# A change to a kernel

A Trainium2 kernel in raw Bass. Each change is traced through the code before it is run; then its result is given, and at the end why.

## The inputs

From the reference program:

~~~python
D_MODEL = 1024
BATCH = 1
SEQ = 256
DEPTH = 2
GRID_W = 64
CTX_LEN = 256
EPS = 1e-6
N_HEADS = 8
HEAD_DIM = 64
V_DIM = 2 * HEAD_DIM
QK_W = N_HEADS * 2 * HEAD_DIM
ATTN_W = N_HEADS * V_DIM
ROPE_HALF = HEAD_DIM // 2
ROPE_BASE = 10000.0
Q_BLOCK = 128
POOL_SIZES = (2, 4, 8, 16)
N_POOL_GROUPS = 4
POOL_W = D_MODEL
POOL_G = POOL_W // N_POOL_GROUPS
CONV_W = D_MODEL
CONV_K = 3
N_BRANCH = 3
N_MOD = 6
N_KEYS = 128
N_EXPERTS = N_KEYS * N_KEYS
PEER_HEADS = 8
PEER_TOPK = 16
PEER_QDIM = 256
PEER_HALF = PEER_QDIM // 2
PEER_CHUNK = 128
Q_OFF = 0
K_OFF = Q_OFF + QK_W
V_OFF = K_OFF + QK_W
POOL_OFF = V_OFF + ATTN_W
CIN_OFF = POOL_OFF + POOL_W
CB_OFF = CIN_OFF + CONV_W
CC_OFF = CB_OFF + CONV_W
GATE_OFF = CC_OFF + CONV_W
IN_W = GATE_OFF + N_BRANCH * D_MODEL
PLE_DIM = 256
MIX_WIDTH = D_MODEL
RET_HEAD_DIM = 128
RET_HEADS = (MIX_WIDTH // 2) // RET_HEAD_DIM
RET_WIDTH = RET_HEADS * RET_HEAD_DIM
MOBA_HEAD_DIM = 128
MOBA_WIDTH = MOBA_HEADS * MOBA_HEAD_DIM
def setup_inputs(seed=0):
    out = dict(first_inputs(seed))
    for name, value in second_inputs(seed + 1).items():
        if name != "x":
            out[name + "_2"] = value
    return out
def setup_inputs(seed=0):
    import zlib
    import numpy as np
    out = dict(_drawn_inputs(seed))
    spreads = {}
    factors = {'q_norm_g': 5.734,
     'k_norm_g': 5.631,
     'lam_vecs': 2.861,
     'attn_norm_g': 4.069,
     'pool_scale': 3.441,
     'norm_g_2': 2.954,
     'ret_norm_g_2': 6.261,
     'q_norm_g_2': 8.0,
     'k_norm_g_2': 8.0,
     'ple_norm_g_2': 15.82}
    for name, (base, spread) in spreads.items():
        noise = np.random.default_rng([zlib.crc32(name.encode()), seed]).standard_normal(out[name].shape)
        drawn = base * np.exp(spread * noise) if base else spread * noise
        out[name] = __import__('jax').numpy.asarray(drawn.astype(out[name].dtype))
    for name, factor in factors.items():
        out[name] = (out[name] * factor).astype(out[name].dtype)
    return out
~~~

## The kernel

This version passes the check below. Parts that the changes do not touch are left out, as marked.

~~~python
import itertools
import math
from contextlib import ExitStack
import numpy as np
import concourse.bass as bass
from concourse import mybir
F32 = mybir.dt.float32
U32 = mybir.dt.uint32
ALU = mybir.AluOpType
ACT = mybir.ActivationFunctionType
AX_X = mybir.AxisListType.X
P = 128
BANK = 512
D = 1024
KC = D // P
SEQ = 256
NT = 2
N_HEADS, HEAD_DIM = 8, 64
# ... lines 19 to 21 left out
K_OFF, V_OFF, POOL_OFF, CIN_OFF, GATE_OFF = 1024, 2048, 3072, 4096, 7168
# ... lines 23 to 37 left out
AHEAD_GATES, AHEAD_BLOCKS = 4, 6
# ... lines 39 to 52 left out
    def inc(self, ins, *key):
        self.n += self.step
        ins.then_inc(self.sem, self.step)
        if key:
            self.counts.put(key, self.n)
        return self.n
# ... lines 59 to 65 left out
    def inc(self, ins, *key):
        self.last = self.ops.inc(ins, *key)
# ... lines 68 to 71 left out
    def wait_ge(self, of, *key):
        signal = of.ops if isinstance(of, Lane) else of
        self.until(signal, signal.counts.at(key))
# ... lines 75 to 79 left out
    def mark(self, *key):
        self.ops.counts.put(key, max(self.ops.n, 1))
# ... lines 82 to 96 left out
class Kernel:
# ... lines 98 to 107 left out
        self.w_in = [signal(f"weights_landed{s}", 16) for s in range(4)]
# ... lines 109 to 135 left out
        self.xT = sb("xT", KC, BANK)
        self.w = [sb(f"w{s}", KC * BANK) for s in range(2)]
        self.big = sb("big", 4, 4 * D)
        self.merged = sb("merged", 4, D)
        self.bb = sb("bb", 16 * 256)
# ... lines 141 to 144 left out
        self.ident = sb("ident", P)
        self.rope = sb("rope", 2, 4, 32)
        self.small = sb("small", 640)
# ... lines 148 to 150 left out
        self.ps = ctx.enter_context(nc.psum_tensor("ps", [P, 8, BANK], F32))
# ... lines 152 to 154 left out
        self.mcol = self.small[:, 320:384]
    def side_lanes(self):
        return [e.beside() for e in (self.pe, self.act, self.dve, self.pool, self.sp)]
    def ba(self, tile):
        return self.big[:, tile, 3 * D:4 * D]
# ... lines 160 to 167 left out
        for dst, src in parts[:-1]:
# ... lines 169 to 171 left out
    def wk(self, s, kc=KC):
        return self.w[s][:, 0:kc * BANK].rearrange("p (k n) -> p k n", k=kc)
# ... lines 174 to 182 left out
    def linear_pe(self, pe, name, lhs, tiles, chunks, out, kc=KC, rows=P, flip=0, guard=None, beside=None):
        nb = len(tiles)
        for c in range(chunks):
            s = c % 2
            pe.wait_ge(self.w_in[s], "w", name, c)
            for i, tile in enumerate(tiles):
                b = (c + flip) % 2 * nb + i
                if c > 1:
                    pe.wait_ge(out, name, "out", c - 2, i)
                if guard:
                    guard(c, i)
                for k in range(kc):
                    ins = pe.e.matmul(self.ps[0:rows, b, :], lhs(k, tile), self.wk(s, kc)[:, k, :], start=k == 0, stop=k == kc - 1)
                pe.inc(ins, name, "mm", c, i)
            if beside:
                beside(c)
    def transposed_pe(self, pe, name, src, n_tiles, banks=8, ready=None):
# ... lines 200 to 221 left out
    def norm_act(self, act, name, tiles):
        junk = self.tmp[:, 0:2, :].rearrange("p a b -> p (a b)")
        for i, tile in enumerate(tiles):
            act.inc(act.x.activation(junk, self.h[:, tile, :], ACT.Square, accum_out=self.small[:, 8 + i:9 + i]))
        act.mark(name, "squares")
    def norm_pool(self, pool, name, n, col=8):
        s = self.small[:, col:col + n]
        pool.wait_ge(self.dve, name, "mean")
        pool.inc(pool.e.tensor_tensor(s, s, self.minus_half.broadcast_to((P, n)), ALU.pow), name, "rstd")
    def norm_dve(self, dve, name, tiles, dst, slots, modulated):
        n = len(tiles)
        gain = None
        if slots is not None:
            gain, shift = self.bc[:, slots[0], :], self.bc[:, slots[2], :]
# ... lines 236 to 244 left out
        for i, tile in enumerate(tiles):
            rstd = self.small[:, 8 + i:9 + i]
# ... lines 247 to 259 left out
    def expert_gain_dve(self, dve, name):
        gain, scale, _ = self.expert_rows()
        for i in range(3):
            dve.wait_ge(self.row_in[3 + i], "row", name, i)
        dve.inc(dve.x.scalar_tensor_tensor(out=gain, in0=scale, scalar=1.0, in1=gain, op0=ALU.add, op1=ALU.mult))
    def expert_norm_act(self, act, l, tile):
        act.wait_ge(self.dve, f"mix{l}", "added", tile)
        act.inc(act.x.activation(self.merged[:, tile, :], self.h[:, tile, :], ACT.Square, accum_out=self.small[:, 8 + tile:9 + tile]), f"norm2{l}0", "squares", tile)
# ... lines 268 to 270 left out
        pool.inc(pool.e.tensor_tensor(s, s, self.minus_half, ALU.pow), name, "rstd", tile)
    def expert_norm_dve(self, dve, name, tile):
        s, out = self.small[:, 8 + tile:9 + tile], self.merged[:, tile, :]
        gain, _, shift = self.expert_rows()
        dve.wait_ge(self.act, name, "squares", tile)
        dve.inc(dve.x.tensor_scalar(s, s, 1.0 / D, EPS, ALU.mult, ALU.add), name, "mean", tile)
        dve.wait_ge(self.pool, name, "rstd", tile)
        dve.inc(dve.x.scalar_tensor_tensor(out=out, in0=self.h[:, tile, :], scalar=s, in1=gain, op0=ALU.mult, op1=ALU.mult))
# ... lines 279 to 286 left out
        for dst, src in [(self.rope[:, :, :, :], d["rope"]), (self.small[:, 312:316], d["mask"])]:
# ... lines 288 to 313 left out
    def mod_pe(self, pe, n):
        cT, slot, bank = self.small[:, 32:48], self.mod_slot[n], 6 + n % 2
        w = self.wk(slot)
        pe.wait_ge(self.w_in[slot], "w", "mod", n)
        if n >= 2:
            pe.wait_ge(self.act, "mod column" if (n - 2) % 12 < 4 else "mod copied", n - 2)
        for k in range(KC):
            for g in range(4):
                pe.e.matmul(self.ps[32 * g:32 * g + 2, bank, 0:P], cT[:, 2 * k:2 * k + 2], w[:, k, g * P:(g + 1) * P], start=k == 0, stop=False)
        for g in range(4):
            m = 4 * n + g
            ins = pe.e.matmul(self.ps[32 * g:32 * g + 2, bank, 0:P], self.ident[0:96, m:m + 1].broadcast_to((96, 2)), self.mrow[0:96, 0:P],
                              start=False, stop=True)
        pe.inc(ins, "mod", n)
        if 0 < n % 12 < 4:
            self.mod_turn_pe(pe, n - 1)
# ... lines 330 to 332 left out
        ins = pe.e.matmul(self.ps[:, 6 + n % 2, P:P + 8], self.mrow[0:98, self.mod_place(n)], picked, start=True, stop=True)
        pe.inc(ins, "mod turned", n)
    def mod_out_act(self, act, n):
        l, c, at = n // 12, n % 12, self.mod_place(n)
        act.wait_ge(self.pe, "mod", n)
        if n >= 3:
            if (n - 3) % 12 < 4:
                act.wait_ge(self.pe, "mod turned", n - 3)
            else:
                act.wait_ge(self.mods_out[n % 3], "mods", n - 3)
        act.inc(act.e.copy(self.mrow[0:98, at], self.ps[0:98, 6 + n % 2, 0:P]), "mod copied", n)
        if 0 < c < 4:
            self.mod_column_act(act, n - 1)
        elif c >= 4:
            act.wait_ge(act, "mod copied", n)
            for g in range(4):
                stored = act.e.dma_start(self.d["mods"][l][:, c * BANK + g * P:c * BANK + (g + 1) * P], self.mrow[32 * g:32 * g + 2, at])
                self.mods_out[n % 3].inc(stored, *(("mods", n) if g == 3 else ()))
# ... lines 351 to 354 left out
    def mod_columns_dve(self, dve, l):
        scale = self.mcol[:, 32 * l + 16:32 * l + 32].rearrange("p (k s) -> p k s", s=2)
        gain = self.small[:, 416 + 8 * l:424 + 8 * l].unsqueeze(2).broadcast_to((P, KC, 2))
        dve.wait_ge(self.bmod_in, "b_mod")
        dve.wait_ge(self.act, "mod column", 12 * l + 3)
        dve.inc(dve.x.scalar_tensor_tensor(out=scale, in0=scale, scalar=1.0, in1=gain, op0=ALU.add, op1=ALU.mult), "mod gain", l)
    def rstd_dve(self, dve, name, tiles, dst):
        n = len(tiles)
        s = self.small[:, 8:8 + n]
        dve.wait_ge(self.act, name, "squares")
        dve.inc(dve.x.tensor_scalar(s, s, 1.0 / D, EPS, ALU.mult, ALU.add), name, "mean")
        dve.wait_ge(self.pool, name, "rstd")
        for i, tile in enumerate(tiles):
            dve.inc(dve.x.tensor_scalar(dst(i), self.h[:, tile, :], self.small[:, 8 + i:9 + i], None, ALU.mult), name, "scaled", i)
    def modulated_pe(self, pe, name, src, n):
        for k in range(KC):
            for t in range(n):
                if not k:
                    pe.wait_ge(self.dve, name, "scaled", t)
                ins = pe.e.transpose(self.ps[:, k, t * P:(t + 1) * P], src(t)[:, k * P:(k + 1) * P], self.ident[:, :])
            pe.inc(ins, name, "turn", k)
    def modulated(self, lane, name, l, streams, dst):
        for k in range(lane is self.dve, KC, 2):
            lane.wait_ge(self.pe, name, "turn", k)
            lane.wait_ge(self.dve, "mod gain", l)
            for i, s in enumerate(streams):
                at = 32 * l + 2 * k + s
                shift, gain = self.mcol[:, at:at + 1], self.mcol[:, at + 16:at + 17]
                out, src = dst[:, k, i * SEQ:(i + 1) * SEQ], self.ps[:, k, i * SEQ:(i + 1) * SEQ]
                if lane is self.act:
                    lane.inc(lane.e.activation(out, src, ACT.Identity, scale=gain, bias=shift))
                else:
                    lane.inc(lane.e.tensor_scalar(out, src, gain, shift, ALU.mult, ALU.add))
        lane.mark(name, "modulated", lane.name)
# ... lines 389 to 403 left out
            dve.inc(dve.x.tensor_scalar(self.ba(tile), self.h[:, tile, :], self.small[:, 8 + tile:9 + tile], None, ALU.mult), name, "scaled", tile)
# ... lines 405 to 410 left out
                pe.wait_ge(self.dve, f"norm0{stream}", "scaled", tile)
# ... lines 412 to 414 left out
    def first_modulated(self, lane, stream, ks):
        for k in ks:
# ... lines 417 to 421 left out
            shift, gain = self.mcol[:, at:at + 1], self.mcol[:, at + 16:at + 17]
            out = self.xT[:, k, stream * SEQ:(stream + 1) * SEQ]
            src = self.ps[:, self.first_bank(stream, k), k % 2 * SEQ:(k % 2 + 1) * SEQ]
# ... lines 425 to 429 left out
    def first_lhs(self, pe):
        def lhs(k, tile):
            pe.wait_ge(self.first_lane(k), f"norm0{tile // 2}", "modulated", k)
            return self.lhs(k, tile)
        return lhs
    def modulated_ready(self, pe, name):
        pe.wait_ge(self.act, name, "modulated", "act")
        pe.wait_ge(self.dve, name, "modulated", "dve")
# ... lines 438 to 494 left out
    def lhs(self, k, tile):
        return self.xT[:, k, tile * P:(tile + 1) * P]
# ... lines 497 to 502 left out
    def project_act(self, act, name, tiles, first, chunks, flip=0, beside=None):
        nb = len(tiles)
        for c in range(chunks):
            for i, tile in enumerate(tiles):
                at = (first(tile) + c) * BANK
                act.wait_ge(self.pe, name, "mm", c, i)
                act.inc(act.e.copy(self.big[:, tile, at:at + BANK], self.ps[:, (c + flip) % 2 * nb + i, :]), name, "out", c, i)
            if beside:
                beside(c)
    def kv_chunk(self, tile):
        return 2 if tile < 2 else 4
# ... lines 514 to 563 left out
    def gated_sp(self, sp, l, branch, product, beside=None):
# ... lines 565 to 582 left out
    def gated_pe(self, pe, l, branch, tiles, product, beside=None):
# ... lines 584 to 618 left out
    def gated_act(self, act, l, branch, tiles, product, beside=None):
# ... lines 620 to 630 left out
    def gated_dve(self, dve, l, branch, tiles, product, first, scale_row=None, beside=None):
        name, n = ("gated", l, branch), len(tiles)
        for c in range(2):
            cols = slice(c * BANK, (c + 1) * BANK)
            for i, tile in enumerate(tiles):
# ... lines 636 to 640 left out
                src = self.big[:, tile, cols]
                if product:
                    src = self.ps[:, 4 + i, :]
# ... lines 644 to 704 left out
    def att_pe(self, pe, l):
        units, key = self.att_units(), ("att", l)
        nu, total = len(units), len(units) * N_HEADS // 2
        def turn(pair, s):
# ... lines 709 to 711 left out
            for i in range(2):
                for tl in range(4 if i else 2):
                    src = self.k_at(tl) if i else self.big[:, tl, 0:D]
# ... lines 715 to 754 left out
    def att_act(self, act, l):
        units, key = self.att_units(), ("att", l)
        nu, total = len(units), len(units) * N_HEADS // 2
        scale = HEAD_DIM ** -0.5
# ... lines 759 to 766 left out
        def exponentials(n):
# ... lines 768 to 771 left out
            for i in range(2):
                act.inc(act.e.activation(st["e"][:, i, :], self.ps[:, b + i, :], ACT.Exp, bias=st["m"][:, i:i + 1],
                                         scale=scale, accum_out=st["m"][:, 2 + i:3 + i]))
# ... lines 775 to 794 left out
    def att_dve(self, dve, l):
        units = self.att_units()
        nu = len(units)
        bank = lambda n: 2 * ((n + 2) % 4)
        scale = HEAD_DIM ** -0.5
# ... lines 800 to 843 left out
            dve.wait_ge(self.pool, "att norm", l, tile, "rstd")
# ... lines 845 to 850 left out
            pool.inc(pool.e.tensor_tensor(ss, ss, self.minus_half.broadcast_to((P, 8)), ALU.pow), "att norm", l, tile, "rstd")
# ... lines 852 to 855 left out
        act.inc(act.x.activation(junk, self.h[:, tile, :], ACT.Square, accum_out=self.small[:, 8 + tile:9 + tile]), name, "squares", tile)
    def tile_mean_dve(self, dve, name, tile):
        s = self.small[:, 8 + tile:9 + tile]
        dve.wait_ge(self.act, name, "squares", tile)
        dve.inc(dve.x.tensor_scalar(s, s, 1.0 / D, EPS, ALU.mult, ALU.add), name, "mean", tile)
    def norm_row(self, name, tile):
        return self.merged[:, 0 if name in ("norm2nd0", "x2T0") else tile, :]
    def tile_rstd_pool(self, pool, name, tile):
        s = self.small[:, 8 + tile:9 + tile]
        pool.wait_ge(self.dve, name, "mean", tile)
        pool.inc(pool.e.tensor_tensor(s, s, self.minus_half, ALU.pow), name, "rstd", tile)
    def tile_normed_dve(self, dve, name, tile, gain=None):
        s, out, h = self.small[:, 8 + tile:9 + tile], self.norm_row(name, tile), self.h[:, tile, :]
        dve.wait_ge(self.pool, name, "rstd", tile)
# ... lines 870 to 879 left out
            pe.inc(ins, name, "turn", 2 * tile + half)
    def tile_turned_act(self, act, name, tile):
        for half in range(2):
            act.wait_ge(self.pe, name, "turn", 2 * tile + half)
# ... lines 884 to 889 left out
        pe.inc(ins, name, "mm", c, tile)
# ... lines 891 to 929 left out
    def layer0_pe(self, pe):
# ... lines 931 to 937 left out
        lhs = self.first_lhs(pe)
# ... lines 939 to 945 left out
        pe.wait_ge(self.dve, "norm01", "modulated", KC - 1)
# ... lines 947 to 974 left out
            pe.inc(ins, f"mT{l}", "turn", 2 * tile + half)
    def mix_product_pe(self, pe, l, tile, c):
        pe.wait_ge(self.w_in[c], "w", f"mix{l}", c)
# ... lines 978 to 982 left out
        pe.inc(ins, f"mix{l}", "mm", c, tile)
    def mix_pe(self, pe, l):
        name = ("gated", l, 0)
        self.after(pe, ("att", l))
        for tile in range(2):
            for c in range(2):
                pe.wait_ge(self.w_in[c], "w", name, "gate", c)
# ... lines 990 to 1000 left out
    def layer0_act(self, act):
# ... lines 1002 to 1019 left out
        for c in range(2):
            for i in range(2):
                act.wait_ge(self.pe, "q0", "mm", c, i)
                act.inc(act.e.copy(self.big[:, i, c * BANK:(c + 1) * BANK], self.ps[:, c * 2 + i, :]), "q0", "out", c, i)
                between_q(c, i)
        act.wait_ge(self.dve, "norm01", "modulated", KC - 1)
# ... lines 1026 to 1041 left out
            act.wait_ge(self.pe, f"mT{l}", "turn", 2 * tile + half)
# ... lines 1043 to 1090 left out
    def mix_residual_dve(self, dve, l, tile, c):
        cols = slice(c * BANK, (c + 1) * BANK)
        hh, t = self.h[:, tile, cols], self.tmp[:, tile, :]
        dve.wait_ge(self.pe, f"mix{l}", "mm", c, tile)
# ... lines 1095 to 1119 left out
    def layer1_sp(self, sp):
# ... lines 1121 to 1139 left out
        sp.wait_ge(self.act, "norm11", "squares")
# ... lines 1141 to 1167 left out
    def band1_pe(self, pe):
# ... lines 1169 to 1171 left out
        pe.wait_ge(self.act, "kv1", "out", 3, 1)
        pe.wait_ge(self.act, "mod copied", 20)
        for cc in (2, 3, 6, 7, 4, 5, 0, 1):
            for j in range(2):
                ins = pe.e.matmul(self.ps[:, cc, 0:SEQ], self.ba(j)[:, cc * P:(cc + 1) * P], band[:, j, cc // 2, :], start=j == 0, stop=j == 1)
            pe.inc(ins, "band", 1, "mm", cc)
    def pool1_product_pe(self, pe, c):
        pooledT, pw = self.bb[:, :].rearrange("p (k t) -> p k t", k=KC), self.pool_w(0)
        for i in range(2):
            for g in range(2):
                for k in range(2):
# ... lines 1183 to 1193 stand in the diff
        pe.wait_ge(self.act, "band", 1, "out", 1)
        self.mod_pe(pe, 21)
        self.pool1_product_pe(pe, 0)
        self.mod_pe(pe, 22)
        self.pool1_product_pe(pe, 1)
        self.mod_pe(pe, 23)
        self.end(pe, "pooled1")
        self.after(pe, "pooled1")
        self.att_pe(pe, 1)
        self.end(pe, ("att", 1))
# ... lines 1204 to 1213 stand in the diff
            act.wait_ge(self.pe, "band", 1, "mm", cc)
            act.inc(act.e.copy(pooledT[:, cc, 0:SEQ], self.ps[:, cc, 0:SEQ]), "band", 1, "out", cc)
        for c in range(3):
            self.mod_out_act(act, 21 + c)
# ... lines 1218 to 1222 left out
    def gate1_dve(self, dve, g):
        sg = self.gate_rows(g % 2)
        dve.wait_ge(self.gate_in[g % 2], "ahead gate in", g)
# ... lines 1226 to 1233 stand in the diff
        for tile in range(2):
            self.heads_norm_dve(dve, 1, tile, self.tmp2)
        for tile in range(2):
            dve.wait_ge(self.act, "kv1", "out", 1, tile)
# ... lines 1238 to 1247 left out
        dve.wait_ge(self.row_in[3], "row", "pool scale", 1)
        for c in range(2):
            self.gate1_dve(dve, 2 + c)
            sg, scale = self.gate_rows(c), self.pool_scale1()[:, c * BANK:(c + 1) * BANK]
            dve.inc(dve.x.tensor_tensor(sg, sg, scale.unsqueeze(1).broadcast_to((P, 2, BANK)), ALU.mult))
# ... lines 1253 to 1259 left out
        self.end(dve, "pooled1")
        self.after(dve, "pooled1")
        self.att_dve(dve, 1)
# ... lines 1263 to 1269 stand in the diff
        self.end(pool, ("att", 1))
        self.att_norm_pool(pool, 1)
# ... lines 1272 to 1274 left out
    def ahead_w(self):
        return self.wk(0), self.w[1][:, 0:3 * D].rearrange("p (k g n) -> p k g n", k=KC, g=3)
    def ahead_prep_sp(self, sp):
        sp.wait_ge(self.pe, "peer00", "scores", STEPS - 1)
        rows = [self.d["norm2_g"][0:1, :], self.mod_row(0, 1, 3)(1), self.mod_row(0, 1, 3)(0)]
        for i, row in enumerate(rows):
            self.load_row(sp, 1 + i, row, "norm201", i, dst=self.bb[:, i * D:(i + 1) * D])
# ... lines 1282 to 1285 left out
    def ahead_prep_pe(self, pe, turn):
        if turn:
            pe.wait_ge(self.act, "norm10", "half modulated", "act")
            pe.wait_ge(self.dve, "norm10", "half modulated", "dve")
        for k in range(4 * turn, 4 * turn + 4):
            for t in range(2):
                if not k:
                    pe.wait_ge(self.dve, "norm10", "scaled", t)
                first = k % 2 * SEQ + t * P
                ins = pe.e.transpose(self.ps[:, 2 + k // 2 % 2, first:first + P], self.ahead_row(t)[:, k * P:(k + 1) * P], self.ident[:, :])
            if k % 2:
                pe.inc(ins, "norm10", "turn", k // 2)
    def ahead_modulated(self, lane, turn):
        lane.wait_ge(self.dve, "mod gain", 1)
        side = 0 if lane is self.act else 1
        lane.wait_ge(self.pe, "norm10", "turn", 2 * turn + side)
        for k in (4 * turn + 2 * side, 4 * turn + 2 * side + 1):
            at = 32 + 2 * k
            shift, gain = self.mcol[:, at:at + 1], self.mcol[:, at + 16:at + 17]
# ... lines 1305 to 1313 left out
    def ahead_sp(self, sp):
        proj_w, conv_w = self.ahead_w()
        for turn in range(KC):
# ... lines 1317 to 1320 left out
        for g in range(AHEAD_BLOCKS):
            yield self.ahead_at(KC + g, 0)
            branch, c = 2 - g // 2, g % 2
            src = self.w_cols(1, GATE_OFF + branch * D + c * BANK) if g < AHEAD_GATES else self.columns("conv_out_w", 1, c)
# ... lines 1325 to 1331 left out
    def ahead_gate_pe(self, pe):
        for g in range(AHEAD_BLOCKS):
            xT = self.aheadT() if g < AHEAD_GATES else self.ahead_convT()
            yield self.ahead_at(KC + g, 0)
            pe.wait_ge(self.w_in[g % 2], "w", "ahead gate", g)
# ... lines 1337 to 1368 left out
    def ahead_pe(self, pe):
        xT, place = self.aheadT(), self.ahead_place()
        proj_w, conv_w = self.ahead_w()
        for turn in range(KC):
            yield self.ahead_at(turn, 0)
            pe.wait_ge(self.w_in[0], "w", "ahead proj", turn)
            if turn:
                pe.wait_ge(self.dve, "ahead", "convolved", turn - 1)
            else:
                self.modulated_ready(pe, "norm10")
                pe.wait_ge(self.act, "peer01", "q out", 15)
# ... lines 1380 to 1384 left out
            pe.wait_ge(self.w_in[1], "w", "ahead conv", turn)
# ... lines 1386 to 1396 left out
        for turn in range(KC):
# ... lines 1398 to 1419 left out
        for turn in range(KC):
# ... lines 1421 to 1433 left out
        plan, at, n = {"emptied": []}, first, 0
# ... lines 1435 to 1441 left out
        at, length, _ = self.plans[name][stage]
# ... lines 1443 to 1446 left out
        use = self.plans[name][stage][2] + n
# ... lines 1448 to 1458 left out
    def side_linear_pe(self, pe, name, stage, chunks, lhs, slots=(0, 1), first=0, n_all=None):
        n_all = n_all or 2 * chunks
        for c in range(chunks):
            s = slots[c % 2]
            for i in range(2):
                n = first + 2 * c + i
                for k in range(KC):
                    if k % 2 == 0:
                        yield self.slot(name, stage, (n + k / KC) / n_all)
                    if k == 0:
                        pe.wait_ge(self.w_in[s], "w", name, stage, c)
# ... lines 1470 to 1489 left out
    def side_gated_pe(self, pe, name, stage, product, lhs, turned, ready=None):
        parts = 2 if product else 1
        for c in range(2):
            s = {None: c, "conv": 0, "pool": 1}[product]
            for i in range(2):
                n = 2 * parts * c + i
                for k in range(KC):
                    if k % 2 == 0:
                        yield self.slot(name, stage, (n + k / KC) / (4 * parts))
                    if k == 0:
                        pe.wait_ge(self.w_in[s], "w", name, stage, "gate", c)
# ... lines 1501 to 1503 left out
            for i in range(2 if product else 0):
# ... lines 1505 to 1508 left out
                if product == "conv":
                    for k in range(KC):
                        if k % 2 == 0:
                            yield self.slot(name, stage, (n + k / KC) / 8)
                        if k == 0:
                            pe.wait_ge(self.w_in[1], "w", name, stage, "product", c)
# ... lines 1515 to 1539 left out
    def side_gated_dve(self, dve, name, stage, product, sg, merged, src, first, scale_row=None):
# ... lines 1541 to 1657 left out
    def ctx_pe(self, pe):
        name, v = "ctx", self.ctx_views()
        lhs = lambda k, i: v["xT"][:, k, i * P:(i + 1) * P]
# ... lines 1661 to 1735 left out
    def ctx_norm_dve(self, dve):
        name = "norm201"
        gain, scale, shift = [self.bb[:, i * D:(i + 1) * D] for i in range(3)]
        for i in range(3):
            dve.wait_ge(self.row_in[1 + i], "row", name, i)
        dve.inc(dve.x.scalar_tensor_tensor(out=gain, in0=scale, scalar=1.0, in1=gain, op0=ALU.add, op1=ALU.mult))
# ... lines 1742 to 1778 left out
        dve.inc(dve.x.tensor_scalar(v["gain"], v["gain"], HEAD_DIM ** -0.5, None, ALU.mult))
# ... lines 1780 to 1783 left out
            dve.inc(dve.x.tensor_tensor(q(n), q(n), v["gain"].unsqueeze(1).broadcast_to((P, 8, 64)), ALU.mult))
# ... lines 1785 to 1833 left out
    def ctx_att_act(self, act):
        name, v = "ctx", self.ctx_views()
        bank = lambda u: self.side_bank(name, "att", 3 * (u // 2) + 1 + u % 2)
# ... lines 1837 to 1844 left out
        for u in range(16):
# ... lines 1846 to 1856 left out
            for a in range(2):
                act.inc(act.e.activation(v["e"][i][:, a, :], self.ps[:, bank(u), a * SEQ:(a + 1) * SEQ], ACT.Exp, bias=v["m"][i][:, a:a + 1],
                                         accum_out=v["m"][i][:, 2 + a:3 + a]))
# ... lines 1860 to 1867 left out
    def ctx_att_dve(self, dve):
# ... lines 1869 to 1891 left out
        for n in range(4):
            yield self.slot(name, "gate0", 0.3, 4)
            dve.wait_ge(self.pool, name, "o rstd")
            dve.inc(dve.x.tensor_tensor(o(n), o(n), ss[:, 4 * n:4 * n + 4].unsqueeze(2).broadcast_to((P, 4, P)), ALU.mult))
            dve.inc(dve.x.tensor_tensor(o(n), o(n), v["att_gain"].unsqueeze(1).broadcast_to((P, 4, P)), ALU.mult))
    def peer_views(self):
# ... lines 1898 to 1901 left out
        v = dict(cand=flat[:, 0:256], cand2=flat[:, 256:512], hot=flat[:, 512:1024].rearrange("p (i k j) -> p i k j", i=2, k=TOPK),
# ... lines 1903 to 1910 left out
                 xT=self.tmp2[:, :, :].rearrange("p a b -> p (a b)").rearrange("p (k t) -> p k t", k=KC),
# ... lines 1912 to 1929 left out
        for at in range(len(order)):
# ... lines 1931 to 1941 left out
    def taken_emptied(self, lane):
        order, name = self.peer_order(), "peer10"
        places = [at for at, (slot, _) in enumerate(self.plan_of[1, 0]) if slot < TAKEN]
        lane.wait_ge(self.dve, name, "dot", max(order[at][1] for at in places if order[at][0] == "u"))
        lane.wait_ge(self.pe, name, "sum", max(order[at][1] for at in places if order[at][0] == "v") // 2)
    def early_at(self):
        at = {}
# ... lines 1949 to 1958 left out
        both = [(i, 0, 2) for i in range(4, 16)]
# ... lines 1960 to 1972 left out
    def peer_sp(self, sp, l, stream, row):
# ... lines 1974 to 1982 left out
        if stream:
            sp.wait_ge(self.dve, "peer00", "summed", 1)
# ... lines 1985 to 1994 left out
    def peer_pe(self, pe, l, stream):
# ... lines 1996 to 1998 left out
        def tokens_turned(tile):
# ... lines 2000 to 2003 left out
                pe.inc(ins, f"{name} xT", "turn", 2 * tile + half)
            pe.wait_ge(self.act, f"{name} xT", "turned", 2 * tile + 1)
        def query(n):
            i, t0, t1 = items[n]
            c, g = i // 4, i % 4
            if stream or n > 1:
                pe.wait_ge(self.w_in[c % 2], "w", name, c)
# ... lines 2011 to 2046 left out
        if stream:
            yield EARLY_Q[0]
            pe.wait_ge(self.dve, f"norm2{l}{stream}", "normed")
            pe.wait_ge(self.dve, "peer00", "dot", 2 * P - 1)
# ... lines 2051 to 2055 left out
            pe.wait_ge(self.act, f"{name} xT", "turned", 3)
# ... lines 2057 to 2078 left out
        for at, (kind, e) in enumerate(self.peer_order()):
            yield at
            part, n = e // PART, e % PART
            if kind == "u":
# ... lines 2083 to 2091 left out
                at_scores, at_turn, _ = self.ahead_of(stream, step)
                if k == at_scores and step + 2 < STEPS:
                    scores(step + 2)
# ... lines 2095 to 2100 stand in the diff
                pe.wait_ge(self.dve, name, "diag", part)
                if part == 4:
                    pe.wait_ge(self.dve, name, "summed", 0)
                if stream and not part:
                    pe.wait_ge(self.dve, "peer00", "summed", 1)
                    self.modulated_ready(pe, "norm10")
# ... lines 2107 to 2117 left out
    def early_turn_pe(self, pe):
        pe.wait_ge(self.dve, "norm2nd0", "normed", 0)
        for half in range(2):
            for j in range(4):
                k = 4 * half + j
                ins = pe.e.transpose(self.ps[:, 5 + half, j * P:(j + 1) * P], self.merged[:, 0, k * P:(k + 1) * P], self.ident[:, :])
# ... lines 2124 to 2129 left out
    def early_pe(self, pe, j, k):
        c = EARLY[j]
        s = self.in2_slot(0, c)
        if not k:
            pe.wait_ge(self.act, "x2T0", "turned", 1)
            pe.wait_ge(self.w_in[s], "w", "in20", c)
        ins = pe.e.matmul(self.ps[:, self.early_bank(j), :], self.early_x()[:, k, :], self.wk(s)[:, k, :], start=k == 0, stop=k == KC - 1)
        if k == KC - 1:
            pe.inc(ins, "early", "mm", c)
    def early_out_act(self, act, j):
# ... lines 2140 to 2142 left out
        act.wait_ge(self.pe, "early", "mm", c)
# ... lines 2144 to 2146 left out
    def peer_act(self, act, l, stream):
        name, p = f"peer{l}{stream}", self.peer_views()
        def tokens_turned(tile):
            for half in range(2):
                act.wait_ge(self.pe, f"{name} xT", "turn", 2 * tile + half)
                act.inc(act.e.copy(p["xT"][:, 4 * half:4 * half + 4, tile * P:(tile + 1) * P],
                                   self.ps[:, (2 if tile else 4) + half, :].rearrange("p (k t) -> p k t", k=4)), f"{name} xT", "turned", 2 * tile + half)
        def query(n):
            i, t0, t1 = self.query_items(stream)[n]
            act.wait_ge(self.pe, name, "q", n)
            act.inc(act.e.copy(p["qT"][:, t0:t1, i, :], self.ps[:, 5 + n % 3, t0 * P:t1 * P].rearrange("p (t n) -> p t n", n=P)), name, "q out", n)
        if stream:
            for half in range(4):
                act.wait_ge(self.pe, f"{name} xT", "turn", half)
                k, t = 4 * (half % 2), half // 2 * P
                act.inc(act.e.copy(p["xT"][:, k:k + 4, t:t + P], self.ps[:, self.token_bank(half), :].rearrange("p (k t) -> p k t", k=4)),
                        f"{name} xT", "turned", half)
# ... lines 2164 to 2176 left out
            self.expert_norm_act(act, l, 1)
            tokens_turned(1)
        paced = self.query_order(stream)
# ... lines 2180 to 2185 stand in the diff
                if e == 6 and not stream:
                    self.gate_exp_act(act, name, p, 1)
                if stream and e == 6:
                    act.wait_ge(self.dve, "peer00", "summed h", 1)
                    self.norm_act(act, "norm10", [0, 1])
# ... lines 2191 to 2193 left out
                    self.gate_exp_act(act, name, p, e // TOPK + 2)
                if e % PART == PART - 1:
                    act.wait_ge(self.dve, name, "inner", e // PART)
# ... lines 2197 to 2202 stand in the diff
                if l and e == 192:
                    self.early_turned_act(act)
                for j, k in early.get(e, ()):
                    if k == KC - 1:
                        self.early_out_act(act, j)
    def gate_exp_act(self, act, name, p, step):
        act.wait_ge(self.dve, name, "gate max", step)
        act.inc(act.e.activation(p["ez"], p["top"], ACT.Exp, bias=p["zr"][:, 0:1], accum_out=p["zr"][:, 1:2]))
        act.mark(name, "gate exp", step)
# ... lines 2212 to 2218 left out
    def route_dve(self, dve, l, name, p, step):
        tile, cols = step // PEER_HEADS, slice(step % PEER_HEADS * TOPK, step % PEER_HEADS * TOPK + TOPK)
        dve.wait_ge(self.pe, name, "scores", step)
        for i in range(2):
            yield from self.top16_dve(dve, p["score"][:, i * P:(i + 1) * P], p["s2"][:, i * P:(i + 1) * P], p["best"][:, 16 * i:16 * i + 16],
                                      p["idx"][:, 16 * i:16 * i + 16])
            if i:
                dve.mark(name, "ranked", step)
# ... lines 2227 to 2261 left out
        dve.inc(dve.x.scalar_tensor_tensor(out=g2, in0=g2, scalar=1.0, in1=x, op0=ALU.add, op1=ALU.mult), name, "weights", part)
# ... lines 2263 to 2271 left out
    def summed_dve(self, dve, name, p, tile, t, h):
# ... lines 2273 to 2277 left out
        dve.mark(name, "summed", tile)
# ... lines 2279 to 2281 left out
        dve.mark(name, "summed h", tile)
    def peer_dve(self, dve, l, stream):
# ... lines 2284 to 2299 left out
        for at, (kind, e) in enumerate(self.peer_order()):
            yield at
# ... lines 2302 to 2307 stand in the diff
                dve.wait_ge(self.act, f"{name} xT", "turned", 3)
            if e == P or stream and not e:
                tokens(tile)
# ... lines 2311 to 2324 left out
            dve.inc(dve.e.tensor_tensor_reduce(out=row, in0=row, in1=p["xc"], scale=1.0, scalar=0.0, op0=ALU.mult, op1=ALU.add,
                                               accum_out=p["hid"][tile][:, e % P:e % P + 1]), name, "dot", e)
            for _ in range(1 if step or stream else 2):
                if k >= LAG or not step:
                    next(routing, None)
            if step % 2 == 0 and k == self.ahead_of(stream, step)[2]:
                dve.wait_ge(self.pe, name, "experts turned", part)
# ... lines 2332 to 2337 stand in the diff
                dve.wait_ge(self.row_in[1], "row", "norm2nd0", 0)
                self.tile_normed_dve(dve, "norm2nd0", 0, self.gain2(0))
            if e % PART == PART - 1:
# ... lines 2341 to 2348 left out
    def ahead_prep_dve(self, dve, p, e):
# ... lines 2350 to 2353 left out
        elif e == 9:
            s = self.small[:, 8:10]
            dve.wait_ge(self.act, "norm10", "squares")
            dve.inc(dve.x.tensor_scalar(s, s, 1.0 / D, EPS, ALU.mult, ALU.add), "norm10", "mean")
        elif e in (18, 19):
            t = e - 18
            dve.wait_ge(self.pool, "norm10", "rstd")
            dve.inc(dve.x.tensor_scalar(self.ahead_row(t), self.h[:, t, :], self.small[:, 8 + t:9 + t], None, ALU.mult), "norm10", "scaled", t)
        elif e - 1 in PREP_AT:
            self.ahead_modulated(dve, PREP_AT.index(e - 1))
    def peer_pool(self, pool, l, stream):
        name, p = f"peer{l}{stream}", self.peer_views()
        order, plan = self.peer_order(), self.plan_of[l, stream]
        for at, (kind, e) in enumerate(order):
            yield at
            if stream and at == 27:
                self.norm_pool(pool, "norm10", 2)
# ... lines 2371 to 2373 left out
            if at == 6 and not stream:
                pool.wait_ge(self.pe, f"mix{l}", "mm", 1, 1)
            if before == "beside":
                pool.wait_ge(self.dve, "ctx", "gate1", "merged", 1, 1)
            elif before is not None:
                held, b = order[before[1]]
                if held == "u":
                    pool.wait_ge(self.dve, before[0], "dot", b)
# ... lines 2382 to 2387 stand in the diff
                    pool.wait_ge(self.dve, name, "experts", e // TOPK)
                table, index = self.d["u"], p["eidx"][tile][:, e % P:e % P + 1]
            else:
# ... lines 2391 to 2395 left out
            self.gathered[slot].inc(ins, name, kind, e)
# ... lines 2397 to 2400 left out
    def bias_sp(self, sp):
# ... lines 2402 to 2405 left out
        for qt in range(2):
            src = bass.AP(self.d["line"].tensor, SEQ - (qt + 1) * P, [[1, P], [BANK, 4], [1, SEQ]])
            self.tables_in.inc(sp.e.dma_start(turned[:, qt, :].rearrange("p (h k) -> p h k", h=4), src))
        self.tables_in.inc(sp.e.dma_start(self.small[:, 512:640], self.d["flip"]), "flip")
    def bias_pe(self, pe):
        pe.wait_ge(self.tables_in, "buckets")
        pe.inc(pe.e.matmul(self.ps[0:4, 7, :], self.small[0:N_BUCKETS, 32:36], self.tmp2[0:N_BUCKETS, 3, :], start=True, stop=True), "line mm")
    def bias_dve(self, dve):
        dve.wait_ge(self.pe, "line mm")
# ... lines 2415 to 2417 left out
        self.bias = self.big[:, 2, 2048:4096]
# ... lines 2419 to 2431 left out
    def second_setup_act(self, act):
        b4 = self.bias.rearrange("p (h q k) -> p h q k", h=4, q=2)
        for qt in range(2):
            for a in range(2):
                act.wait_ge(self.pe, "bias mm", qt, a)
                act.inc(act.e.copy(b4[:, 2 * a:2 * a + 2, qt, :], self.ps[:, 4 + 2 * qt + a, :].rearrange("p (h k) -> p h k", h=2)), "bias", qt, a)
    def second_setup_pool(self, pool):
        b4 = self.bias.rearrange("p (h q k) -> p h q k", h=4, q=2)
        for qt in range(2):
            pool.wait_ge(self.act, "bias", qt, 1)
# ... lines 2442 to 2444 left out
        part, turn, s = (0, c // 2, c % 2) if c < 4 else (1, c % 2, (c - 4) // 2)
# ... lines 2446 to 2455 left out
    def second_sp(self, sp, i):
# ... lines 2457 to 2472 left out
        else:
            sp.wait_ge(self.pe, "in20", "mm", 5, 1)
        for c in range(2):
            src, dst = self.columns("w_ple_2", i, c), self.ple_w[i][c]
# ... lines 2477 to 2486 left out
    def in2_pe(self, pe, i, c, t):
        s = self.in2_slot(i, c)
        pe.wait_ge(self.w_in[s], "w", f"in2{i}", c)
# ... lines 2490 to 2492 left out
    def second_first_pe(self, pe):
# ... lines 2494 to 2496 left out
        pe.wait_ge(self.act, "bias", 1, 1)
# ... lines 2498 to 2574 left out
    def in2_out_act(self, act, i, c, t):
        act.wait_ge(self.pe, f"in2{i}", "mm", c, t)
# ... lines 2577 to 2709 left out
        pool.inc(pool.e.tensor_tensor(s, s, self.minus_half.broadcast_to((P, n)), ALU.pow), *key, "rstd")
# ... lines 2711 to 3024 left out
def program(nc, arrays, known):
# ... lines 3026 to 3029 left out
    dram["line"] = nc.dram_tensor("line", (4, BANK), F32).ap()
# ... lines 3031 to 3045 left out
~~~

## The check

Each version is built for the chip and then run in the instruction-level simulator with its race detector on. The run must end, and the outputs must be finite and agree with the reference within bounds. A version can fail by a data race, a semaphore race, a deadlock, NaN or inf, wrong values, a read of memory that it has not written, or a refusal by the build. The simulator fills memory that was never written with NaN and refuses most reads of bytes that still belong to an earlier tile.

## Change 1, to the kernel above

~~~diff
--- before.py
+++ after.py
@@ -1183,11 +1183,61 @@
                     ins = pe.e.matmul(self.ps[:, self.product1_bank(c, i), g * 256:(g + 1) * 256],
                                       pooledT[:, 4 * c + 2 * g + k, i * P:(i + 1) * P], pw[:, 2 * c + g, k, :], start=k == 0, stop=k == 1)
             pe.inc(ins, self.gated1(1), "product", c, i)
+    def early11_x(self, k):
+        return self.bb[:, :].rearrange("p (k t) -> p k t", k=KC)[:, k, 0:P]
+    def early11_pe(self, pe):
+        pe.wait_ge(self.dve, "early11", "scaled")
+        pe.wait_ge(self.dve, "peer01", "dot", 2 * P - 1)
+        for k in range(KC):
+            ins = pe.e.transpose(self.ps[:, k // 4, k % 4 * P:(k % 4 + 1) * P], self.merged[:, 2, k * P:(k + 1) * P], self.ident[:, :])
+        pe.inc(ins, "early11", "turn")
+    def early11_modulated(self, lane):
+        lane.wait_ge(self.pe, "early11", "turn")
+        for k in range(4) if lane is self.act else range(4, KC):
+            self.modulate1(lane, self.early11_x(k), self.ps[:, k // 4, k % 4 * P:(k % 4 + 1) * P], k)
+        lane.mark("early11", "modulated", lane.name)
+    def modulate1(self, lane, out, src, k):
+        at = 32 + 2 * k + 1
+        shift, gain = self.mcol[:, at:at + 1], self.mcol[:, at + 16:at + 17]
+        if lane is self.act:
+            lane.inc(lane.e.activation(out, src, ACT.Identity, scale=gain, bias=shift))
+        else:
+            lane.inc(lane.e.tensor_scalar(out, src, gain, shift, ALU.mult, ALU.add))
+    def late11_modulated(self, lane):
+        lane.wait_ge(self.pe, "norm11", "turn")
+        for k in range(4) if lane is self.act else range(4, KC):
+            self.modulate1(lane, self.xT[:, k, SEQ + P:2 * SEQ], self.ps[:, 4 + k // 4, k % 4 * P:(k % 4 + 1) * P], k)
+        lane.mark("norm11", "modulated", lane.name)
+    def kv1_lhs(self, k, tile):
+        return self.early11_x(k) if tile == 2 else self.lhs(k, tile)
+    def kv1_pe(self, pe, c, i, ks):
+        for k in ks:
+            ins = pe.e.matmul(self.ps[:, 2 * (c % 2) + i, :], self.kv1_lhs(k, 2 + i), self.wk(c % 2)[:, k, :], start=k == 0, stop=k == KC - 1)
+        if ks[-1] == KC - 1:
+            pe.inc(ins, "kv1", "mm", c, i)
     def layer1_pe(self, pe):
+        pe.wait_ge(self.w_in[0], "w", "kv1", 0)
+        self.modulated_ready(pe, "early11")
+        self.kv1_pe(pe, 0, 0, range(KC))
         self.after(pe, "peer01")
-        self.modulated_pe(pe, "norm11", lambda i: self.ba(2 + i), 2)
+        pe.wait_ge(self.w_in[1], "w", "kv1", 1)
+        self.kv1_pe(pe, 1, 0, range(4))
+        pe.wait_ge(self.dve, "norm11", "scaled", 0)
+        for k in range(KC):
+            ins = pe.e.transpose(self.ps[:, 4 + k // 4, k % 4 * P:(k % 4 + 1) * P], self.ba(3)[:, k * P:(k + 1) * P], self.ident[:, :])
+        pe.inc(ins, "norm11", "turn")
+        self.kv1_pe(pe, 1, 0, range(4, KC))
         self.modulated_ready(pe, "norm11")
-        self.linear_pe(pe, "kv1", self.lhs, [2, 3], 4, self.act, beside=lambda c: self.mod_pe(pe, 16 + c))
+        self.kv1_pe(pe, 0, 1, range(KC))
+        self.mod_pe(pe, 16)
+        self.kv1_pe(pe, 1, 1, range(KC))
+        self.mod_pe(pe, 17)
+        for c in (2, 3):
+            pe.wait_ge(self.w_in[c % 2], "w", "kv1", c)
+            for i in range(2):
+                pe.wait_ge(self.act, "kv1", "out", c - 2, i)
+                self.kv1_pe(pe, c, i, range(KC))
+            self.mod_pe(pe, 16 + c)
         self.mod_pe(pe, 20)
         self.band1_pe(pe)
         pe.wait_ge(self.w_in[0], "w", self.gated1(1), "product", 0)
@@ -1204,10 +1254,15 @@
         self.mix_pe(pe, 1)
     def layer1_act(self, act):
         self.after(act, "peer01")
-        self.norm_act(act, "norm11", [2, 3])
+        self.norm_act(act, "norm11", [3])
         act.inc(act.e.copy(self.xT[:, :, 0:SEQ], self.aheadT()))
-        self.modulated(act, "norm11", 1, (1,), self.xT[:, :, SEQ:2 * SEQ])
-        self.project_act(act, "kv1", [2, 3], self.kv_chunk, 4, beside=lambda c: self.mod_out_act(act, 16 + c))
+        self.late11_modulated(act)
+        for c, i in ((0, 0), (1, 0), (0, 1), (1, 1), (2, 0), (2, 1), (3, 0), (3, 1)):
+            tile, at = 2 + i, (self.kv_chunk(2 + i) + c) * BANK
+            act.wait_ge(self.pe, "kv1", "mm", c, i)
+            act.inc(act.e.copy(self.big[:, tile, at:at + BANK], self.ps[:, 2 * (c % 2) + i, :]), "kv1", "out", c, i)
+            if i:
+                self.mod_out_act(act, 16 + c)
         self.mod_out_act(act, 20)
         pooledT = self.bb[:, :].rearrange("p (k t) -> p k t", k=KC)
         for cc in (2, 3, 6, 7, 4, 5, 0, 1):
@@ -1226,8 +1281,8 @@
         dve.inc(dve.x.tensor_scalar(sg, sg, 0.5, 0.5, ALU.mult, ALU.add))
     def layer1_dve(self, dve):
         self.after(dve, "peer01")
-        self.rstd_dve(dve, "norm11", [2, 3], lambda i: self.ba(2 + i))
-        self.modulated(dve, "norm11", 1, (1,), self.xT[:, :, SEQ:2 * SEQ])
+        self.rstd_dve(dve, "norm11", [3], lambda i: self.ba(3))
+        self.late11_modulated(dve)
         dve.wait_ge(self.ahead_in, "ahead in")
         dve.wait_ge(self.proj_out, "ahead gate", 4)
         dve.wait_ge(self.conv_out_sem, "ahead gate", 5)
@@ -1263,7 +1318,7 @@
         self.end(dve, ("att", 1))
         self.mix_dve(dve, 1)
     def layer1_pool(self, pool):
-        self.norm_pool(pool, "norm11", 2)
+        self.norm_pool(pool, "norm11", 1)
         for tile in range(4):
             self.norm_rope_pool(pool, 1, tile)
         self.end(pool, "pooled1")
@@ -2095,6 +2150,8 @@
                 if k == at_turn and step % 2 == 0:
                     turn_experts(part)
                 continue
+            if stream and e == 230:
+                self.early11_pe(pe)
             if n == 0:
                 turn_weights(part)
             if n == 1:
@@ -2180,6 +2237,8 @@
         early = self.early_at() if l else {}
         for at, (kind, e) in enumerate(self.peer_order()):
             yield at
+            if stream and kind == "v" and e == 234:
+                self.early11_modulated(act)
             if kind == "u":
                 for q in paced.get(e, ()):
                     query(q)
@@ -2197,6 +2256,9 @@
                     if e >= PART:
                         act.wait_ge(self.pe, name, "weights turned", e // PART - 1)
                     act.inc(act.e.activation(p["g2"], p["g1"], ACT.Tanh), name, "tanh", e // PART)
+                if stream and e == 168:
+                    act.wait_ge(self.dve, name, "summed h", 0)
+                    act.inc(act.x.activation(self.merged[:, 2, :], self.h[:, 2, :], ACT.Square, accum_out=self.small[:, 10:11]), "early11", "squares", 2)
                 if l and e == 162:
                     act.wait_ge(self.dve, name, "summed h", 0)
                     self.tile_squares_act(act, "norm2nd0", 0)
@@ -2302,6 +2364,8 @@
             if kind == "v":
                 if e % PART == 0:
                     self.diag_dve(dve, name, p, e // PART)
+                if stream and e == 234:
+                    self.early11_modulated(dve)
                 continue
             tile, part, step, k = e // P, e // PART, e // TOPK, e % TOPK
             if stream and not e:
@@ -2332,6 +2396,11 @@
                 if part >= 2:
                     dve.wait_ge(self.pe, name, "sum", 16 * (part - 2) + 15)
                 dve.inc(dve.x.tensor_copy(p["eidxT"][part % 2], p["turnedE"]), name, "eidxT", part)
+            if stream and e == 176:
+                self.tile_mean_dve(dve, "early11", 2)
+            if stream and e == 200:
+                dve.wait_ge(self.pool, "early11", "rstd", 2)
+                dve.inc(dve.x.tensor_scalar(self.merged[:, 2, :], self.h[:, 2, :], self.small[:, 10:11], None, ALU.mult), "early11", "scaled")
             if l and e == 165:
                 self.tile_mean_dve(dve, "norm2nd0", 0)
             if l and e == 182:
@@ -2382,6 +2451,8 @@
                 else:
                     pool.wait_ge(self.pe, before[0], "sum", b // 2)
             if kind == "u":
+                if stream and e == 196:
+                    self.tile_rstd_pool(pool, "early11", 2)
                 if l and e == 180:
                     self.tile_rstd_pool(pool, "norm2nd0", 0)
                 if e % TOPK == 0:
~~~

### Trace

1. Hunks in order.
   - PE: helpers `early11_*`, `late11_*`, `kv1_*`. `layer1_pe` computes kv1 chunk 0 of tile 2 before `after(pe, "peer01")`, in the order (0,0), (1,0), (0,1), (1,1), then c=2,3. PSUM banks 0–5; bb, `merged[:, 2]`, xT.
   - ACT, DVE, Pool in layer1: "norm11" shrinks to tile 3; kv1 copies follow the new order.
   - peer PE: `early11_pe` at v 230. peer ACT: modulation at v 234, squares at u 168.
   - peer DVE: modulation at v 234, mean at u 176, scaling at u 200. peer Pool: rstd at u 196.

2. Statistic chain. ACT runs `act.wait_ge(self.dve, name, "summed h", 0)`, squares `h[:, 2, :]` and accumulates into `small[:, 10:11]` under ("early11","squares",2). `tile_mean_dve` waits for that key and publishes "mean",2. Pool waits for it and publishes "rstd",2. DVE waits for that, scales, and publishes ("early11","scaled"). Every key is put before its wait and the names agree. Column 10 is 8+tile for tile 2; norm10 uses `small[:, 8:10]`, so those columns are disjoint.

3. Can the chain lock? For stream 1, Pool at u 196 needs DVE at u 176, which needs ACT at u 168, which needs DVE's "summed h" for tile 0. In peer10 the same loops have ACT at 162 waiting for "summed h",0 and DVE at 165 needing ACT's squares, so in DVE's walk of the shared order the sum precedes u 165. The new waits sit at 168 and 176, later than both. Pool's stop at 196 withholds only gathers from that position on, and DVE needs none of them to reach 176. No cycle.

4. `merged[:, 2]` is first ACT's junk output, then DVE's scaled row. Would the junk write overlap an earlier read of the normed tokens? ACT waits for ("peer01 xT","turn",half) before its copies, so the PE's token transposes are complete. DVE's `tokens(0)` at e=0 precedes "summed h",0 on DVE. DVE writes after Pool's rstd, which is downstream of ACT's squares. These printed orders close it; `tokens` and other views of merged are left out.

5. `early11_pe` at v 230. The hook follows the `continue` of the u branch, so it fires once. It waits for "scaled" and for "dot",255. The v loop waits for "diag" of each part; the bound `16 * (part - 2) + 15` makes PART 32, so v 224 needs weights of part 7, hence dots 224–255. Those waits are met before v 230 and PE holds up nothing they need. The transposes fill banks 0 (k 0–3) and 1 (k 4–7): column (k%4)*128, last 384:512, four per bank. A transpose that clears written-bits harms nothing here, as each result is complete in itself.

6. Do running sums live in banks 0 and 1? At stream 1, part 0 the PE waits `self.modulated_ready(pe, "norm10")`, and norm10's transposes use banks `2 + k // 2 % 2`, that is 2 and 3. This points to sums in 2 and 3. The wait for the last dot fits a token operand in 0 and 1. The lines that assign these banks are left out.

7. Modulation. ACT takes k 0–3 from bank 0, DVE k 4–7 from bank 1, so no bank is shared. `lane is self.act` is the test `ahead_modulated` already makes within this phase. `at = 32 + 2 * k + 1` equals 32*l+2k+s for l=1, s=1; the gain is 16 further on, at most column 63 of 64. The wait for "mod gain" is gone, but `ahead_modulated` made both lanes wait for it earlier in peer01. Both operands are legal: the engines read PSUM and write SBUF.

8. `early11_x(k)` is `bb[:, 512k : 512k+128]`. Who else holds bb then? ctx_norm's rows in `bb[:, 0:3D]` belong to norm201, consumed before peer01's tokens. `aheadT()` is still live, since `layer1_act` copies it afterwards; its definition is left out. If it occupied the same columns, values would be wrong, but nothing printed shows this. The strided choice leaves columns 128:512 of each group alone. The next printed writer, pooledT, waits for "band", which follows all kv1 matmuls on the PE.

9. First kv1 matmuls. (0,0) writes bank 0 after `modulated_ready(pe, "early11")`, so both readers of early11 are done. w[0] is awaited by its own key. Layer1's SP is unchanged and its visible wait on ("norm11","squares") still has a mark. Other SP lines are left out.

10. After "peer01": (1,0) opens bank 2 with k 0–3, transposes go to banks 4 and 5, then k 4–7 finish bank 2. A start flag clears only its own bank by the Trainium skill's page "PSUM — Partial Sum Buffer", so the open sum survives. The tile-3 row is `ba(3)`, awaited by "scaled",0; `rstd_dve` uses `small[:, 8:9]` and Pool n=1. `modulated_ready(pe, "norm11")` precedes (0,1) in bank 1 and (1,1) in bank 3. Chunks 2 and 3 wait for out(c-2,i), covering banks 0 to 3.

11. Key order. ACT copies follow exactly the PE order, then mod_out 16 and 17 at i=1, matching mod_pe after (0,1) and (1,1). w[0] for c=2 may be reloaded after mm(0,1), which is the last chunk-0 use. DVE's wait for out(1,tile) comes after out(0,tile) in both tiles. Chunks 2 and 3 of tile 3 overwrite `ba(3)` at columns 3072:4096 only after matmuls queued behind its transposes.

12. xT tile 2 is no longer written. `kv1_lhs` sends tile 2 to bb; the printed layer-1 products use tiles 0 and 1. Tile 3 is written at `SEQ + P:2 * SEQ`, matching `lhs(k, 3)`. This closes.

13. Weighing: no printed line gives a fault. The riskiest access is the early write of bb, with banks 0 and 1 next; the dot wait closes the banks as far as shown, while bb rests on left-out views. The forecast is a pass, with remaining risk in overlap with `aheadT()`.

Verdict before the run: it passes the check (chance of passing: 69 in 100).

### Result

The version passed the check.

## Why change 1 passed

A near version failed with a data race:

~~~text
PsumBankConflict: PSUM bank conflict (core 0): Activation READ(ps) and the earlier DVE READ(ps) both use PSUM bank 0, partitions 0-31, and nothing orders them: the earlier instruction is DVE instruction #2573 and engine Activation is only synchronized with DVE instructions through #2571.
[cut]
~~~

From that version to this one:

~~~diff
--- before.py
+++ after.py
@@ -1194,5 +1194,5 @@
     def early11_modulated(self, lane):
         lane.wait_ge(self.pe, "early11", "turn")
-        for k in range(lane is self.dve, KC, 2):
+        for k in range(4) if lane is self.act else range(4, KC):
             self.modulate1(lane, self.early11_x(k), self.ps[:, k // 4, k % 4 * P:(k % 4 + 1) * P], k)
         lane.mark("early11", "modulated", lane.name)
@@ -1206,5 +1206,5 @@
     def late11_modulated(self, lane):
         lane.wait_ge(self.pe, "norm11", "turn")
-        for k in range(lane is self.dve, KC, 2):
+        for k in range(4) if lane is self.act else range(4, KC):
             self.modulate1(lane, self.xT[:, k, SEQ + P:2 * SEQ], self.ps[:, 4 + k // 4, k % 4 * P:(k % 4 + 1) * P], k)
         lane.mark("norm11", "modulated", lane.name)
~~~

The place most easily broken is the reading of freshly turned PSUM by two engines at once. `early11_modulated` starts ACT and DVE on the same `lane.wait_ge(self.pe, "early11", "turn")`, and nothing orders the two engines against each other there. Four transposes share a bank, because the source is `self.ps[:, k // 4, ...]`.

In the near version `range(lane is self.dve, KC, 2)` gave ACT k 0, 2, 4, 6 and DVE k 1, 3, 5, 7. Both therefore read bank 0 (k 0 to 3) and bank 1 (k 4 to 7). The message names an Activation read and a DVE read of bank 0; these are the early reads, since of the two loops that differ only that one reads bank 0; the late one reads banks 4 and 5.

The passing line `range(4) if lane is self.act else range(4, KC)` gives ACT bank 0 alone and DVE bank 1 alone. The same line in `late11_modulated` gives ACT bank 4 and DVE bank 5. Whether the near version's late split would have been reported too is not run.

The deciding rule is in the message. The Trainium skill's page "PSUM — Partial Sum Buffer" agrees: two engines on one bank and quadrant collide even when both read disjoint columns.

On a chip. No chip run of this version is shown, and a pass in the simulator leaves that open.

The trace in hindsight. Step 7 decided it: ACT on bank 0, DVE on bank 1. The late split over banks 4 and 5 was not tested separately; step 10 only placed the transposes. Steps 4, 6, 8 and 9 rested partly on left-out lines: other views of `merged`, the banks of the running sums, `aheadT()` and SP's loads. Step 6 inferred sums in banks 2 and 3. The pass settles that, in the simulated run, early writes to bb and to banks 0 and 1 raised no race and left values within bounds; it does not show where those views lie.

To carry over. When a change divides the draining of transposes between ACT and DVE after one shared PE wait, compute the PSUM bank of every index each engine reads, and check that no bank falls to both.
